# A change to a kernel

A Trainium2 kernel in raw Bass for eight cores. Each change is traced through the code before it is run; then its result is given, and at the end why.

## The inputs

From the reference program:

~~~python
D_MODEL = 1024
BATCH = 4
SEQ = 8192
DEPTH = 1
HEAD_DIM = 64
HEADS_PER_GROUP = 4
DILATED_PATTERNS = ((128, 1), (512, 4), (2048, 16))
N_GROUPS_A = 3
N_HEADS_A = N_GROUPS_A * HEADS_PER_GROUP
ATTN_WIDTH = N_HEADS_A * HEAD_DIM
ATTN_OUT_WIDTH = HEADS_PER_GROUP * HEAD_DIM
ALIBI_SPAN = 8.0
MASK_VALUE = -1e30
CONV_WIDTH = 768
CONV_K = 3
N_BRANCHES = 2
IN_COLS = 3 * ATTN_WIDTH + 3 * CONV_WIDTH + N_BRANCHES * D_MODEL
N_EXPERT_GROUPS = 4
EXPERTS_PER_GROUP = 8
N_EXPERTS = N_EXPERT_GROUPS * EXPERTS_PER_GROUP
TOP_K_WITHIN = 2
EXPERT_FF = 512
RMS_EPS = 1e-6
kernel_name = "hybrid_dilated_attn_shortconv_hmoe_encoder"
def setup_inputs(seed: int = 0) -> dict:
    key = jax.random.key(seed)
    ks = jax.random.split(key, 20)
    f32 = jnp.float32
    D = D_MODEL
    def nrm(k, shape, fan_in):
        return jax.random.normal(k, shape, f32) * (fan_in ** -0.5)
    return {
        "x": jax.random.normal(ks[0], (BATCH, SEQ, D), f32),
        "norm_mix_g": 1.0 + 0.02 * jax.random.normal(ks[1], (DEPTH, D), f32),
        "w_in": nrm(ks[2], (DEPTH, D, IN_COLS), D),
        "b_gate": 0.01 * jax.random.normal(ks[3], (DEPTH, N_BRANCHES * D), f32),
        "conv_w": nrm(ks[4], (DEPTH, CONV_K, CONV_WIDTH), CONV_K),
        "w_attn_out": nrm(ks[5], (DEPTH, ATTN_OUT_WIDTH, D), ATTN_OUT_WIDTH),
        "w_conv_out": nrm(ks[6], (DEPTH, CONV_WIDTH, D), CONV_WIDTH),
        "w_out": nrm(ks[7], (DEPTH, D, D), D),
        "norm_ffn_g": 1.0 + 0.02 * jax.random.normal(ks[8], (DEPTH, D), f32),
        "w_route_group": nrm(ks[9], (DEPTH, D, N_EXPERT_GROUPS), D),
        "b_route_group": 0.01 * jax.random.normal(ks[10], (DEPTH, N_EXPERT_GROUPS), f32),
        "w_route_expert": nrm(ks[11], (DEPTH, D, N_EXPERTS), D),
        "b_route_expert": 0.01 * jax.random.normal(ks[12], (DEPTH, N_EXPERTS), f32),
        "w1": nrm(ks[13], (DEPTH, N_EXPERTS, D, EXPERT_FF), D),
        "w3": nrm(ks[14], (DEPTH, N_EXPERTS, D, EXPERT_FF), D),
        "w2": nrm(ks[15], (DEPTH, N_EXPERTS, EXPERT_FF, D), EXPERT_FF),
        "norm_final_g": 1.0 + 0.02 * jax.random.normal(ks[16], (D,), f32),
    }
~~~

## The kernel

This version passes the check below. Parts that the changes do not touch are left out, as marked.

~~~python
import numpy as np
from contextlib import ExitStack
import concourse.bass as bass
import concourse.mybir as mybir
from concourse.bass_utils import run_bass_kernel_spmd
F32 = mybir.dt.float32
BF16 = mybir.dt.bfloat16
I32 = mybir.dt.int32
AF = mybir.ActivationFunctionType
ALU = mybir.AluOpType
AX = mybir.AxisListType
D = 1024
U = 2048
HALO = 1024
EXT = U + 2 * HALO
NT_EXT = EXT // 128
NT_OWN = U // 128
DIL = (1, 4, 16)
# ... lines 19 to 34 left out
def sl_(start, step, n=128):
    return slice(start, start + (n - 1) * step + 1, step)
# ... lines 37 to 39 left out
class Late:
    def __init__(self, fn):
        self.fn = fn
# ... lines 43 to 48 left out
class Buf:
    __slots__ = ("name", "w", "r", "sem", "cnt", "bar")
    def __init__(self, name, bar=True):
        self.name = name
        self.bar = bar
        self.w = None
        self.r = {}
        self.sem = None
        self.cnt = 0
class Sched:
    CE = ("pe", "act", "dve", "pool")
    ALL = ("pe", "act", "dve", "pool", "sp")
    def __init__(self, nc, es):
        self.nc = nc
        self.es = es
        self.prog = {e: [] for e in self.ALL}
        self.esem = {e: es.enter_context(nc.semaphore("es_" + e)) for e in self.CE}
        self.ecnt = {e: 0 for e in self.CE}
        self.waited = {e: {} for e in self.ALL}
        self.nsem = 0
        self.ninstr = 0
        self.dma_bufs = []
        self.semcache = {}
        self.regs = {}
    def _wait(self, eng, ev):
        if ev is None:
            return
        sem, val = ev
        if eng == "pe" and sem is self.esem["pe"]:
            return
        key = id(sem)
        if self.waited[eng].get(key, 0) >= val:
            return
        self.waited[eng][key] = val
        self.prog[eng].append(("w", None, sem, val))
    def _deps(self, eng, reads, writes):
        for b in reads:
            self._wait(eng, b.w)
        for b in writes:
            self._wait(eng, b.w)
            for ev in list(b.r.values()):
                self._wait(eng, ev)
    def _commit(self, ev, reads, writes):
        sem, val = ev
        for b in reads:
            b.r[id(sem)] = ev
# ... lines 95 to 97 left out
    def op(self, eng, fns, reads=(), writes=()):
        self._deps(eng, reads, writes)
        if not isinstance(fns, (list, tuple)):
            fns = [fns]
        calls = [f(REC) for f in fns]
        for c in calls[:-1]:
            self.prog[eng].append(("i", c, None, 0))
        self.ecnt[eng] += 1
        sem = self.esem[eng]
        self.prog[eng].append(("i", calls[-1], sem, 1))
        ev = (sem, self.ecnt[eng])
        self._commit(ev, reads, writes)
        self.ninstr += len(fns)
        return ev
    def dma(self, q, fn, reads=(), writes=(), sembuf=None):
        self._deps(q, reads, writes)
        b = sembuf
        if b.sem is None:
            if b.name in self.semcache:
                old = self.semcache[b.name]
                b.sem, b.cnt = old.sem, old.cnt
                self.dma_bufs.remove(old)
            else:
                b.sem = self.es.enter_context(self.nc.semaphore("ds%d" % self.nsem))
# ... lines 122 to 125 left out
        self.prog[q].append(("i", fn(REC), b.sem, 16))
        ev = (b.sem, b.cnt)
        self._commit(ev, reads, writes)
        return ev
    def replay(self, eng, e):
        for kind, c, sem, inc in self.prog[eng]:
            if kind == "w":
                e.wait_ge(sem, inc)
            elif kind == "f":
                c(e)
            else:
# ... lines 137 to 151 left out
                if sem is not None:
                    ins.then_inc(sem, inc)
    def reg(self, e, key, ap, hi, mod=1):
# ... lines 155 to 158 left out
    def run(self, eng, fn, reads=()):
        self._deps(eng, reads, ())
        self.prog[eng].append(("f", fn, None, 0))
    def barrier(self, engs=None, skip=()):
        engs = engs or self.ALL
        for e in engs:
            for x in self.CE:
                if self.ecnt[x] > 0:
                    self._wait(e, (self.esem[x], self.ecnt[x]))
        for b in self.dma_bufs:
            if b.bar and b not in skip:
                for e in engs:
                    self._wait(e, (b.sem, b.cnt))
def build_nc(NU):
    nc = bass.Bass("TRN2", target_bir_lowering=False)
    es_outer = ExitStack()
    with es_outer as es:
        S = Sched(nc, es)
        def din(name, shape):
            return nc.dram_tensor(name, list(shape), F32, kind="ExternalInput").ap()
        x_d = din("x", [NU, EXT, D])
# ... lines 180 to 197 left out
        abias_d = din("abias", [128, 3 * 2 * 4 * 128])
# ... lines 199 to 204 left out
        def sb(name, shape, dt):
            return es.enter_context(nc.sbuf_tensor(name, list(shape), dt))
        ident_bf = sb("ident_bf", [128, 128], BF16)
        ones_bf = sb("ones_bf", [128, 64], BF16)
        g1col = sb("g1col", [128, 8], F32)
        g2col = sb("g2col", [128, 8], F32)
# ... lines 211 to 225 left out
        arena = sb("arena", [128, ARENA // 4], F32)
        def view(off, shape, dt):
            n = 1
            for s_ in shape[1:]:
                n *= s_
            esz = 2 if dt == BF16 else 4
            nb = n * esz
            assert off % 4 == 0 and nb % 4 == 0 and off + nb <= ARENA, (off, nb)
            ap = arena[:, off // 4:(off + nb) // 4]
            if dt != F32:
                ap = ap.bitcast(dt)
            if len(shape) == 3:
                ap = ap.rearrange("p (a b) -> p a b", a=shape[1])
            elif len(shape) == 4:
                ap = ap.rearrange("p (a b c) -> p a b c", a=shape[1], b=shape[2])
            return ap
        KB = 1024
        banks = [es.enter_context(nc.psum_tensor("bank%d" % i, [128, 512], F32)) for i in range(8)]
        pb = [Buf("bank%d" % i) for i in range(8)]
# ... lines 245 to 253 left out
        S.dma("pool", lambda e: e.dma_start(out=ident_bf[:, :], in_=ident_d[:, :]), writes=[b_ident], sembuf=b_ident)
        def load_consts():
            for q, b, dst, src in (
                    ("sp", b_const, g1col[:, :], g1_d[:, :]),
                    ("sp", b_const, g2col[:, :], g2_d[:, :]),
                    ("sp", b_const, bgate[:, :], bg_d[:, :]),
                    ("sp", b_const, cwcol[:, :, :], cw_d.rearrange("p (c k) -> p c k", k=3)),
                    ("sp", b_const, br_bc[:, 0:4], brg_d.partition_broadcast(128)),
                    ("sp", b_const, br_bc[:, 4:36], bre_d.partition_broadcast(128)),
                    ("sp", b_const, kbias[:, :], kb_d[:, :]),
                    ("sp", b_const, rc[:, :], rc_d[:, :]),
                    ("pool", b_constp, wr_bf[:, :, 0:4], wrg_d.rearrange("(c p) n -> p c n", p=128)),
                    ("pool", b_constp, wr_bf[:, :, 4:36], wre_d.rearrange("(c p) n -> p c n", p=128))):
                S.dma(q, lambda e, dst=dst, src=src: e.dma_start(out=dst, in_=src), sembuf=b)
            for b in (b_const, b_constp):
                b.w = (b.sem, b.cnt)
        S.op("dve", [lambda e: e.memset(ones_bf[:, :], 1.0), lambda e: e.memset(mhalf[:, :], -0.5)], writes=[b_ones])
        def norm_sq(src_ap, src_bufs, sq_ap, sq_buf, si):
            st = b_stat[si % 64]
            ca = stat_a[:, si % 64:si % 64 + 1]
            S.op("act", lambda e: e.activation(out=sq_ap, in_=src_ap, func=AF.Square, accum_out=ca),
                 reads=src_bufs, writes=[sq_buf, st])
        def norm_rstd(si):
            st = b_stat[si % 64]
            ca = stat_a[:, si % 64:si % 64 + 1]
            cb = stat_b[:, si % 64:si % 64 + 1]
            cc = stat_c[:, si % 64:si % 64 + 1]
            S.op("pool", lambda e: e.tensor_scalar(out=cb, in0=ca, scalar1=1.0 / D, scalar2=1e-6, op0=ALU.mult, op1=ALU.add),
                 reads=[], writes=[st])
            S.op("pool", lambda e: e.tensor_tensor(out=cc, in0=cb, in1=mhalf[:, 0:1], op=ALU.pow), reads=[b_ones], writes=[st])
            return cc, st
        def norm_fin(src_ap, src_bufs, gcol, dst_ap, dst_buf, xn_ap, xn_buf, si, pbank, on_dve=False):
            st = b_stat[si % 64]
            cc = stat_c[:, si % 64:si % 64 + 1]
            if on_dve:
                S.op("dve", lambda e: e.tensor_scalar(out=xn_ap, in0=src_ap, scalar1=cc, scalar2=None, op0=ALU.mult),
                     reads=src_bufs + [st], writes=[xn_buf])
            else:
                S.op("act", lambda e: e.activation(out=xn_ap, in_=src_ap, func=AF.Identity, scale=cc),
                     reads=src_bufs + [st], writes=[xn_buf])
            pt = bank_bf(pbank)
            S.op("pe", [lambda e, c=c: e.transpose(out=pt[:, c, :], in_=xn_ap[:, c * 128:(c + 1) * 128], identity=ident_bf[:, :])
                        for c in range(8)], reads=[xn_buf, b_ident], writes=[pb[pbank]])
            S.op("dve", lambda e: e.tensor_tensor(out=dst_ap, in0=pt[:, :, :], in1=gcol[:, :].unsqueeze(2).to_broadcast([128, 8, 128]), op=ALU.mult),
                 reads=[pb[pbank], b_const], writes=[dst_buf])
        b_wb = Buf("wb", bar=False)
        pc = [0]
        def precast(n):
            if pc[0] >= 3 * NE:
                return
            S._wait("pool", (S.esem["pe"], S.ecnt["pe"]))
            while n > 0 and pc[0] < 3 * NE:
# ... lines 306 to 308 left out
                js = slice(j * 4096, (j + 1) * 4096)
                S.dma("pool", lambda e, ex=ex, js=js: e.dma_start(out=wb_d[ex][:, js], in_=wexp_d[ex][:, js]), sembuf=b_wb)
# ... lines 311 to 340 stand in the diff
            def load_qkv(g):
# ... lines 342 to 372 stand in the diff
            pTs = [view(A3 + i * KB, [128, 512], BF16) for i in range(NSL)]
            Ssb = [view(A3 + 4 * KB + i * 2 * KB, [128, 512], F32) for i in range(NSL)]
            b_pT = [Buf("pT%d" % i) for i in range(NSL)]
# ... lines 376 to 381 stand in the diff
            pbi = 0
            evac_i = 0
            for g in range(3):
                dil = DIL[g]
# ... lines 386 to 392 stand in the diff
                    if evac_i % 2 == 0:
                        S.op("act", lambda e: e.copy(out=dst, in_=src), reads=reads, writes=writes)
                    else:
                        S.op("dve", lambda e: e.tensor_copy(out=dst, in_=src), reads=reads, writes=writes)
                for c in range(2):
# ... lines 398 to 404 stand in the diff
                        S.op("act", lambda e: e.copy(out=q_sb[0:64, c, 0, tb * 512:(tb + 1) * 512], in_=banks[bk][0:64, :]), reads=[pb[bk]], writes=[b_q])
                        S.op("dve", lambda e: e.tensor_copy(out=q_sb[64:128, c, 1, tb * 512:(tb + 1) * 512], in_=banks[bk][64:128, :]), reads=[pb[bk]], writes=[b_q])
                precast(1)
# ... lines 408 to 420 stand in the diff
                for i0 in range(0, len(vlist), 2):
                    if i0 == 8:
                        precast(1)
                    bk = pbi % 4
                    pbi += 1
                    pair = vlist[i0:i0 + 2]
# ... lines 427 to 436 stand in the diff
                    evac(v_sb[:, vl0:vl0 + n, :], banks[bk][:, 0:256 * n].rearrange("p (a b) -> p a b", a=n), [pb[bk]], [b_v])
                if g + 1 < 3:
                    load_qkv(g + 1)
# ... lines 440 to 443 left out
                def emit_S(i):
                    r, j, kk = steps[i]
                    kt = j + kk
                    bk = 2 + (i % NSL)
                    ks = HALO + r + dil * (128 * kt - 64) - kbase
                    qs = r + dil * 128 * j
                    fns = []
# ... lines 451 to 455 left out
                    sl = i % NSL
# ... lines 457 to 462 left out
                def emit_rest(i):
                    r, j, kk = steps[i]
                    kt = j + kk
                    sl = i % NSL
                    vl = vt_local(g, r, kt)
                    nb = 6 + ((i // 2) % 2)
                    fns = []
                    for hp in range(2):
                        for h in (hp, 2 + hp):
                            fns.append(lambda e, h=h, hp=hp, nb=nb: e.matmul(
                                banks[nb][64 * hp:64 * hp + 64, (h // 2) * 128:(h // 2 + 1) * 128], lhsT=v_sb[:, vl, h * 64:(h + 1) * 64],
                                rhs=pTs[sl][:, h * 128:(h + 1) * 128], start=(kk == 0 and h == hp), stop=(kk == 1),
                                skip_group_check=True, tile_position=(0, 64 * hp)))
# ... lines 476 to 491 left out
                emit_S(2)
                for i in range(len(steps)):
# ... lines 494 to 500 stand in the diff
            ybT = view(A1, [128, 6, U], BF16)
            b_attn, b_yb = Buf("attn_T"), Buf("ybT")
            def attn_norm(tb):
                blk = slice(tb * 512, (tb + 1) * 512)
# ... lines 505 to 509 left out
            UW = U + 2
            cg_sb = [view(o, [128, 512], F32) for o in (A1 + 44 * KB + 512, A3 + 22 * KB)]
            cge = view(A1 + 46 * KB + 512, [128, 4], F32)
            c1_sb = [view(A1 + 24 * KB + i * 2 * KB, [128, 512], F32) for i in range(2)]
            u_sb = [view(A1 + 28 * KB + i * 8256, [128, UW], F32) for i in range(2)]
            b_cg = [Buf("cg%d" % i) for i in range(2)]
# ... lines 516 to 530 stand in the diff
                      writes=[b_bun[sl][2]], sembuf=b_bun[sl][2])
                S.dma("pool", lambda e: e.dma_start(out=wg_b[sl].rearrange("p a c n -> p (a c n)"), in_=wgt_d[dcol]),
                      writes=[b_bun[sl][0]], sembuf=b_bun[sl][0])
            def conv_in(c, tb, it):
                wv_ = wcv[c % 2]
# ... lines 536 to 542 stand in the diff
                                                      start=(dc == 0), stop=(dc == 7)) for dc in range(8)]
# ... lines 544 to 553 stand in the diff
                S.op("pe", mm(bC, 0, own, 0, 512), reads=[bwv] + hb, writes=[pb[bC]])
                S.op("act", lambda e: e.copy(out=cg_sb[ss], in_=banks[bA][:, :]), reads=[pb[bA]], writes=[b_cg[ss]])
                S.op("dve", lambda e: e.tensor_tensor(out=uu[:, 1 + tb * 512:513 + tb * 512], in0=cg_sb[ss], in1=banks[bB][:, :], op=ALU.mult),
                     reads=[b_cg[ss], pb[bB]], writes=[b_u[c % 2]])
            def conv_out(c, tb, it):
                ss = it % 2
                c1 = c1_sb[ss]
                uu = u_sb[c % 2]
# ... lines 562 to 564 left out
                S.op("dve", lambda e: e.scalar_tensor_tensor(out=c1, in0=uu[:, o + 1:o + 513], scalar=cwcol[:, c, 1:2], in1=c1, op0=ALU.mult, op1=ALU.add),
                     reads=[b_u[c % 2]], writes=[b_c1[ss]])
                S.op("dve", lambda e: e.scalar_tensor_tensor(out=c1, in0=uu[:, o + 2:o + 514], scalar=cwcol[:, c, 2:3], in1=c1, op0=ALU.mult, op1=ALU.add),
# ... lines 568 to 576 stand in the diff
            load_wcv(1)
            S.dma("pool", lambda e: e.dma_start(out=wout_sb.rearrange("p c n -> p (c n)"), in_=wout_d), writes=[b_wout], sembuf=b_wout)
            its = [(c, tb) for c in range(6) for tb in range(4)]
            for it, (c, tb) in enumerate(its):
                if tb == 1 and 1 <= c < 5:
                    load_wcv(c + 1)
                if c == 5 and tb in (0, 2):
                    load_bundle(tb // 2)
                conv_in(c, tb, it)
                if it > 0:
# ... lines 587 to 620 stand in the diff
                    S.op("pe", [lambda e, c=c: e.matmul(banks[bYB][:, :], lhsT=wco_b[sl][:, c, :], rhs=ybT[:, c, blk],
                                                        start=(c == 0), stop=(c == 5)) for c in range(6)],
# ... lines 623 to 632 stand in the diff
                    S.op("act", lambda e: e.activation(out=g1s, in_=banks[bG1][:, :], func=AF.Sigmoid, bias=bgate[:, 8 + dcol:9 + dcol]),
                         reads=[pb[bG1], b_const], writes=[b_gt[gs + 1]])
                    S.op("dve", lambda e: e.tensor_tensor(out=g0s, in0=g0s, in1=banks[bYA][:, :], op=ALU.mult),
# ... lines 636 to 673 stand in the diff
                norm_sq(acc[ot], [b_xin[ot]], sq4, b_sq4, ot)
                norm_rstd(ot)
            for ot in range(NT_OWN):
                if ot + 3 < NT_OWN:
                    p4_wout(ot + 3)
                if ot + 2 < NT_OWN:
                    norm_sq(acc[(ot + 2) % NXI], [b_xin[(ot + 2) % NXI]], sq4, b_sq4, ot + 2)
                    norm_rstd(ot + 2)
                p4_rest(ot)
                if ot >= 1:
# ... lines 684 to 693 stand in the diff
        w1v = view(KEEP, [128, T], F32)
        w2v = view(KEEP + 128, [128, T], F32)
# ... lines 696 to 699 left out
        off = [0, 0]
        def rv(shape, dt=F32):
# ... lines 702 to 705 left out
            if off[0] + nb > off[1]:
                off[0], off[1] = regions.pop(0)
            assert off[0] + nb <= off[1], (off, nb)
# ... lines 709 to 717 stand in the diff
        c4 = rc[:, 288:292]
        c8 = rc[:, 292:300]
# ... lines 720 to 763 left out
        cmp6 = rv([128, 5])
# ... lines 765 to 774 stand in the diff
        ring8 = arena[:, :].bitcast(mybir.dt.uint8)
        ring_at = lambda r, o, n: ring8[:, bass.ds(r + 2 * o, 2 * n)].bitcast(BF16)
        regs = {}
        def ring_load(j):
# ... lines 779 to 782 left out
            S.dma("sp", lambda e: e.dma_start(out=Late(lambda: ring_at(regs["ld"][1], 0, WROW)),
                                              in_=Late(lambda: wb_d[bass.ds(regs["ld"][0], 1)].rearrange("a p n -> p (a n)")),
                                              cond=Late(lambda: regs["ld"][2])),
                  reads=[b_wb], writes=[b_ring[j % RING]], sembuf=b_ring[j % RING])
        def gather(j):
            S.dma("pool", lambda e: e.indirect_dma_start(out=xg[j % NXG], out_offset=None, in_=xn_d,
                                                         in_offset=bass.IndirectOffsetOnAxis(ap=tok_i[:, j:j + 1], axis=0),
                                                         bounds_check=Late(lambda: NTOK - 1), oob_is_err=False),
                  reads=[b_tok], writes=[b_xg[j % NXG]], sembuf=b_xg[j % NXG])
        S.op("pool", [lambda e, i=i: e.memset(xg[i], 0.0) for i in range(NXG)], writes=b_xg)
        coarse = logits[:, :, 0:4]
        fine = logits[:, :, 4:36].rearrange("p t (g e) -> p t g e", g=4)
        LG = [b_log]
        def bc(ap, n):
# ... lines 797 to 860 left out
        dv(lambda e: e.tensor_reduce(out=q6, in_=cmp6, axis=AX.X, op=ALU.add))
        dv(lambda e: e.scalar_tensor_tensor(out=ek[:, 2:3], in0=q6, scalar=-float(RING), in1=ek[:, 2:3], op0=ALU.mult, op1=ALU.add))
        dv(lambda e: e.tensor_scalar(out=ek[:, 2:3], in0=ek[:, 2:3], scalar1=float(2 * WROW), scalar2=None, op0=ALU.mult))
        S.op("dve", lambda e: e.tensor_copy(out=tab_i, in_=ek), reads=[b_r], writes=[b_tab])
        S.barrier(("sp", "dve", "pool"))
        NEARLY = 3
        for j in range(NEARLY):
            ring_load(j)
        for hf in range(2):
            dv(lambda e, hf=hf: e.tensor_tensor(out=Sv[:, hf * 16:(hf + 1) * 16, :], in0=banks[hf][:, :].rearrange("p (t e) -> p t e", e=NE),
                                                in1=offs.unsqueeze(1).to_broadcast([128, 16, NE]), op=ALU.add), [pb[hf]])
# ... lines 872 to 910 left out
        dv(lambda e: e.tensor_tensor(out=w1v, in0=pg, in1=sg, op=ALU.mult), (), [b_gate])
# ... lines 912 to 918 stand in the diff
        hid = [view(o2 + 4 * KB + i * KB, [128, 512], BF16) for i in range(2)]
        b_hid = [Buf("hid%d" % i) for i in range(2)]
        hT2 = [view(o2 + 6 * KB + i * KB, [128, 4, 128], BF16) for i in range(2)]
        b_hT2 = [Buf("hT2%d" % i) for i in range(2)]
# ... lines 923 to 929 stand in the diff
            S.op("pe", [lambda e, c=c: e.transpose(out=pt[:, c, :], in_=xv[:, c * 128:(c + 1) * 128], identity=ident_bf[:, :]) for c in range(8)],
                 reads=[b_xg[j % NXG], b_ident], writes=[pb[0]])
            S.op("dve", lambda e: e.tensor_tensor(out=xT[j % 3], in0=pt[:, :, :], in1=g2col[:, :].unsqueeze(2).to_broadcast([128, 8, 128]), op=ALU.mult),
# ... lines 933 to 952 left out
        def m_down(j):
            for hf in range(2):
                bk = 4 + 2 * (j % 2) + hf
# ... lines 956 to 964 left out
            S.dma("pool", lambda e: e.indirect_dma_start(out=z_d, out_offset=bass.IndirectOffsetOnAxis(ap=tok2_i[:, j:j + 1], axis=0),
                                                         in_=ys[j % NYS], in_offset=None, bounds_check=Late(lambda: 2 * NTOK - 1), oob_is_err=False),
                  reads=[b_ys[j % NYS], b_tok], sembuf=b_ys[j % NYS])
# ... lines 968 to 986 left out
        S.barrier()
        gF = view(0, [128, D], F32)
        b_gF = Buf("gF")
        S.dma("sp", lambda e: e.dma_start(out=gF, in_=gf_d.partition_broadcast(128)), writes=[b_gF], sembuf=b_gF)
# ... lines 991 to 999 left out
        def c_load(t):
            i = t % NC_
            S.dma("sp", lambda e: e.dma_start(out=xrs[i], in_=x1_d[t * 128:(t + 1) * 128, :]), writes=[b_xr[i]], sembuf=b_xr[i])
            S.dma("sp", lambda e: e.dma_start(out=yas[i].rearrange("p k d -> p (k d)"), in_=z_d[t * 256:(t + 1) * 256, :].rearrange("(p k) d -> p (k d)", k=2)),
                  writes=[b_ya[i]], sembuf=b_ya[i])
# ... lines 1005 to 1015 left out
        for t in range(T):
            if t + 1 < T:
                c_add(t + 1)
            sl = t % 4
# ... lines 1020 to 1022 left out
            S.dma("sp", lambda e, t=t, sl=sl: e.dma_start(out=out_d[t * 128:(t + 1) * 128, :], in_=ost[sl]),
                  reads=[b_ost[sl]], sembuf=b_ost[sl])
            if t + NC_ - 1 < T:
                c_load(t + NC_ - 1)
        for b in S.dma_bufs:
            S._wait("sp", (b.sem, b.cnt))
# ... lines 1029 to 1058 left out
def key_bias(unit_start, seq_len):
    kb = np.zeros((128, NVT_ALL), dtype=np.float32)
    p = np.arange(128)
    for g in range(3):
        dil = DIL[g]
# ... lines 1064 to 1114 left out
        for uu in range(NU):
# ... lines 1116 to 1126 left out
    if NU not in _NC_CACHE:
# ... lines 1128 to 1146 left out
~~~

## The check

Each version is built for the chip and then run in the instruction-level simulator with its race detector on. The run must end, and the outputs must be finite and agree with the reference within bounds. A version can fail by a data race, a semaphore race, a deadlock, NaN or inf, wrong values, a read of memory that it has not written, or a refusal by the build. The simulator fills memory that was never written with NaN and refuses most reads of bytes that still belong to an earlier tile.

## Change 1, to the kernel above

~~~diff
--- before.py
+++ after.py
@@ -311,30 +311,48 @@
             b_wb.w = (b_wb.sem, b_wb.cnt)
         logits = view(198 * KB, [128, NTT, 36], F32)
         b_log = Buf("logits")
+        A1 = 64 * KB
+        A3 = 160 * KB
         NXS = 8
-        xts = [view(64 * KB + i * 4 * KB, [128, D], F32) for i in range(NXS)]
+        hT = view(0, [128, 8, EXT], BF16)
+        b_hT = [Buf("hT%d" % t) for t in range(8)]
         b_xt = [Buf("xt%d" % i) for i in range(NXS)]
-        late_st = []
-        def p1_dma(u, t):
-            S.dma("sp", lambda e: e.dma_start(out=xts[t % NXS], in_=x_d[u, t * 128:(t + 1) * 128, :]),
-                  writes=[b_xt[t % NXS]], sembuf=b_xt[t % NXS])
+        b_xn = [Buf("xn%d" % i) for i in range(4)]
+        b_sq = Buf("sq")
+        b_xin = [Buf("xin%d" % i) for i in range(7)]
+        b_xn4 = [Buf("xn4_%d" % i) for i in range(5)]
+        def zero_q(b):
+            z = view(A1, [128, 2, 2, U], BF16)
+            S.op("dve", lambda e: e.memset(z[64:128, :, 0, :], 0.0), writes=[b])
+            S.op("pool", lambda e: e.memset(z[0:64, :, 1, :], 0.0), writes=[b])
+        def hcol(u, c):
+            return (c + 2048 * u) % EXT
+        def hbuf(u, c0, n):
+            c = hcol(u, c0)
+            return b_hT[c // 512:(c + n - 1) // 512 + 1]
+        class P1:
+            def __init__(self, u, t0, tiles, xts, bxt, xns, bxn, sq, banks_, si0, dve_odd):
+                self.u, self.t0, self.n = u, t0, tiles
+                self.xts, self.bxt, self.xns, self.bxn, self.sq = xts, bxt, xns, bxn, sq
+                self.banks, self.si0, self.dve_odd = banks_, si0, dve_odd
+            def dma(self, i):
+                if i < self.n:
+                    xt, b, t, u = self.xts[i % len(self.xts)], self.bxt[i % len(self.xts)], self.t0 + i, self.u
+                    S.dma("sp", lambda e: e.dma_start(out=xt, in_=x_d[u, t * 128:(t + 1) * 128, :]), writes=[b], sembuf=b)
+            def stat(self, i):
+                if i < self.n:
+                    k = i % len(self.xts)
+                    norm_sq(self.xts[k], [self.bxt[k]], self.sq, b_sq, self.si0 + i)
+                    norm_rstd(self.si0 + i)
+            def fin(self, i):
+                k, m = i % len(self.xts), i % len(self.xns)
+                c = hcol(self.u, (self.t0 + i) * 128)
+                norm_fin(self.xts[k], [self.bxt[k]], g1col, hT[:, :, c:c + 128], b_hT[c // 512], self.xns[m], self.bxn[m],
+                         self.si0 + i, self.banks[i % len(self.banks)], on_dve=self.dve_odd and i % 2 == 1)
         for u in range(NU):
-            if u > 0:
-                S.barrier(skip=late_st)
-            hT = view(0, [128, 8, EXT], BF16)
-            b_hT = [Buf("hT%d" % t) for t in range(8)]
-            xns = [view(108 * KB + i * 2 * KB, [128, D], BF16) for i in range(2)]
-            b_xn = [Buf("xn%d" % i) for i in range(2)]
-            sq = view(124 * KB, [128, D], BF16)
-            b_sq = Buf("sq")
-            if u == 0:
-                for t in range(NXS - 1):
-                    p1_dma(u, t)
-                    if t == 3:
-                        load_consts()
             A1 = 64 * KB
             A3 = 160 * KB
-            wqkv = view(A1 + 48 * KB, [128, 3, 8, 256], BF16)
+            wqkv = view(A1 + 16 * KB, [128, 3, 8, 256], BF16)
             b_wqkv = [Buf("wqkv_%d" % j) for j in range(3)]
             ab_sb = view(A3 + 12 * KB, [128, 6, 512], F32)
             b_ab = Buf("abias")
@@ -342,31 +360,43 @@
                 for j in range(3):
                     S.dma("pool", lambda e, j=j, g=g: e.dma_start(out=wqkv[:, j, :, :].rearrange("p c n -> p (c n)"), in_=wqkv_d[g][j]),
                           writes=[b_wqkv[j]], sembuf=b_wqkv[j])
-            load_qkv(0)
             if u == 0:
+                p1 = P1(0, 0, NT_EXT, [view(128 * KB + i * 4 * KB, [128, D], F32) for i in range(NXS)], b_xt,
+                        [view(96 * KB + i * 2 * KB, [128, D], BF16) for i in range(4)], b_xn, view(104 * KB, [128, D], BF16), (0, 1, 2, 3), 0, True)
+                for t in range(NXS - 1):
+                    p1.dma(t)
+                    if t == 3:
+                        load_consts()
                 S.op("dve", lambda e: e.memset(ones_sq[:, :], 1.0), writes=[b_rc2])
-            for t in range(2):
-                norm_sq(xts[t], [b_xt[t]], sq, b_sq, t)
-                norm_rstd(t)
-            for t in range(NT_EXT):
-                if t + NXS - 1 < NT_EXT:
-                    p1_dma(u, t + NXS - 1)
-                if t + 2 < NT_EXT:
-                    norm_sq(xts[(t + 2) % NXS], [b_xt[(t + 2) % NXS]], sq, b_sq, t + 2)
-                    norm_rstd(t + 2)
-                norm_fin(xts[t % NXS], [b_xt[t % NXS]], g1col, hT[:, :, t * 128:(t + 1) * 128], b_hT[t // 4],
-                         xns[t % 2], b_xn[t % 2], t, t % 2, on_dve=(t % 2 == 1))
-                if t == NT_EXT - NXS:
-                    S.dma("sp", lambda e: e.dma_start(out=ab_sb, in_=abias_d.rearrange("p (a b) -> p a b", a=6)), writes=[b_ab], sembuf=b_ab)
-            S.barrier()
-            if u == 0:
+                b_q0 = Buf("q")
+                zero_q(b_q0)
+                for t in range(2):
+                    p1.stat(t)
+                for t in range(NT_EXT):
+                    p1.dma(t + NXS - 1)
+                    p1.stat(t + 2)
+                    p1.fin(t)
+                    if t == 8:
+                        S._wait("pool", (S.esem["pe"], S.ecnt["pe"]))
+                        load_qkv(0)
+                S.barrier()
                 S.op("dve", [lambda e: e.tensor_copy(out=Lb[:, :], in_=rc[:, 0:128]), lambda e: e.tensor_copy(out=iob[:, :], in_=rc[:, 128:256])],
                      reads=[b_const], writes=[b_rc2])
+            else:
+                b_wqkv = b_wqkv_next
+                S.barrier(skip=b_xin + b_xn4)
             q_sb = view(A1, [128, 2, 2, U], BF16)
-            k_sb = view(A1 + 16 * KB, [128, 2, EXT], BF16)
-            v_sb = view(A1 + 32 * KB, [128, 32, 256], BF16)
-            b_q, b_k, b_v = Buf("q"), Buf("k"), Buf("v")
-            S.op("dve", [lambda e: e.memset(q_sb[64:128, :, 0, :], 0.0), lambda e: e.memset(q_sb[0:64, :, 1, :], 0.0)], writes=[b_q])
+            k_sb = view(A1 + 28 * KB, [128, 2, EXT], BF16)
+            v_sb = view(A1 + 44 * KB, [128, 32, 256], BF16)
+            b_k, b_v = Buf("k"), Buf("v")
+            if u == 0:
+                b_q = b_q0
+            else:
+                b_q = Buf("q")
+                for b in b_xin:
+                    b_q.r[id(b.sem)] = (b.sem, b.cnt)
+                zero_q(b_q)
+            S.dma("sp", lambda e: e.dma_start(out=ab_sb, in_=abias_d.rearrange("p (a b) -> p a b", a=6)), writes=[b_ab], sembuf=b_ab)
             acc_od = view(128 * KB, [128, 4, U], F32)
             b_acc_od = Buf("acc_od")
             NSL = 4
@@ -376,6 +406,10 @@
             b_Ssb = [Buf("Ssb%d" % i) for i in range(NSL)]
             wcv = [view(A3 + 24 * KB + i * 6 * KB, [128, 3, 8, 128], BF16) for i in range(2)]
             b_wcv = [Buf("wcv%d" % i) for i in range(2)]
+            if u > 0:
+                for b in b_xin + b_xn4:
+                    for d in (b_k, b_wcv[0]):
+                        d.r[id(b.sem)] = (b.sem, b.cnt)
             def load_wcv(c):
                 S.dma("pool", lambda e: e.dma_start(out=wcv[c % 2].rearrange("p j c n -> p (j c n)"), in_=wcv_d[c]),
                       writes=[b_wcv[c % 2]], sembuf=b_wcv[c % 2])
@@ -386,7 +420,8 @@
                 bw = b_wqkv
                 kbase = HALO - 64 * dil
                 klen = U + 128 * dil
-                kblocks = [(kbase + o, min(512, klen - o)) for o in range(0, klen, 512)]
+                kcuts = [kbase, 2048, kbase + klen] if u > 0 else [kbase, kbase + klen]
+                kblocks = [(o, min(512, hi - o)) for lo, hi in zip(kcuts, kcuts[1:]) for o in range(lo, hi, 512)]
                 def evac(dst, src, reads, writes):
                     nonlocal evac_i
                     evac_i += 1
@@ -398,7 +433,7 @@
                     for tb in range(4):
                         bk = pbi % 4
                         pbi += 1
-                        t0 = HALO + tb * 512
+                        t0 = hcol(u, HALO + tb * 512)
                         S.op("pe", [lambda e, dc=dc, bk=bk, c=c, t0=t0: e.matmul(banks[bk][:, :], lhsT=wqkv[:, 0, dc, c * 128:(c + 1) * 128],
                                                                               rhs=hT[:, dc, t0:t0 + 512], start=(dc == 0), stop=(dc == 7))
                                     for dc in range(8)], reads=[bw[0], b_hT[t0 // 512]], writes=[pb[bk]])
@@ -408,13 +443,14 @@
                 for c in range(2):
                     if c == 1:
                         precast(1)
-                    for t0, kn in kblocks:
+                    for e0, kn in kblocks:
                         bk = pbi % 4
                         pbi += 1
+                        t0 = hcol(u, e0)
                         S.op("pe", [lambda e, dc=dc, bk=bk, c=c, t0=t0, kn=kn: e.matmul(banks[bk][:, 0:kn], lhsT=wqkv[:, 1, dc, c * 128:(c + 1) * 128],
                                                                               rhs=hT[:, dc, t0:t0 + kn], start=(dc == 0), stop=(dc == 7))
                                     for dc in range(8)], reads=[bw[1]] + b_hT[t0 // 512:(t0 + kn - 1) // 512 + 1], writes=[pb[bk]])
-                        evac(k_sb[:, c, t0 - kbase:t0 - kbase + kn], banks[bk][:, 0:kn], [pb[bk]], [b_k])
+                        evac(k_sb[:, c, e0 - kbase:e0 - kbase + kn], banks[bk][:, 0:kn], [pb[bk]], [b_k])
                 nkt = NVT[g] // dil
                 vlist = [(r, kt) for r in range(dil) for kt in range(nkt)]
                 precast(1)
@@ -427,10 +463,17 @@
                     fns = []
                     for pi, (r, kt) in enumerate(pair):
                         s0 = HALO + r + dil * (128 * kt - 64)
-                        for dc in range(8):
-                            fns.append(lambda e, dc=dc, bk=bk, pi=pi, s0=s0: e.matmul(
-                                banks[bk][:, pi * 256:(pi + 1) * 256], lhsT=hT[:, dc, sl_(s0, dil)],
-                                rhs=wqkv[:, 2, dc, :], start=(dc == 0), stop=(dc == 7)))
+                        if u > 0 and s0 < 2048 <= s0 + 127 * dil:
+                            parts = [(hcol(u, s0), 0, 64), (hcol(u, s0 + 64 * dil), 64, 64)]
+                            assert s0 + 63 * dil < 2048 <= s0 + 64 * dil
+                        else:
+                            parts = [(hcol(u, s0), 0, 128)]
+                        for h0, po, pn in parts:
+                            kw = {} if pn == 128 else dict(tile_position=(0, po), skip_group_check=True)
+                            for dc in range(8):
+                                fns.append(lambda e, dc=dc, bk=bk, pi=pi, h0=h0, po=po, pn=pn, kw=kw: e.matmul(
+                                    banks[bk][po:po + pn, pi * 256:(pi + 1) * 256], lhsT=hT[:, dc, sl_(h0, dil, pn)],
+                                    rhs=wqkv[:, 2, dc, :], start=(dc == 0), stop=(dc == 7), **kw))
                     S.op("pe", fns, reads=[bw[2]] + b_hT, writes=[pb[bk]])
                     vl0 = vt_local(g, pair[0][0], pair[0][1])
                     n = len(pair)
@@ -494,7 +537,7 @@
                     if i + 3 < len(steps):
                         emit_S(i + 3)
                     emit_rest(i)
-                    if i % 10 == 9:
+                    if i % 8 == 7:
                         precast(1)
             S.barrier()
             attn_T = view(A3, [128, 2, U], BF16)
@@ -516,15 +559,16 @@
             b_cge = Buf("cge")
             b_u = [Buf("u%d" % i) for i in range(2)]
             b_c1 = [Buf("c1_%d" % i) for i in range(2)]
-            bo = [A3 + 8 * KB, A3 + 15 * KB, A3 + 24 * KB, A3 + 31 * KB]
-            b_bun = [[Buf("bun%d_%d" % (i, j)) for j in range(3)] for i in range(4)]
+            NBU = 3
+            bo = [A3 + 8 * KB, A3 + 15 * KB, A3 + 24 * KB]
+            b_bun = [[Buf("bun%d_%d" % (i, j)) for j in range(3)] for i in range(NBU)]
             wg_b = [view(o, [128, 2, 8, 128], BF16) for o in bo]
             wao_b = [view(o + 4 * KB, [128, 2, 128], BF16) for o in bo]
             wco_b = [view(o + 4 * KB + 512, [128, 6, 128], BF16) for o in bo]
             wout_sb = view(A1 + 47 * KB, [128, 8, D], BF16)
             b_wout = Buf("wout")
             def load_bundle(dcol):
-                sl = dcol % 4
+                sl = dcol % NBU
                 S.dma("pool", lambda e: e.dma_start(out=wao_b[sl].rearrange("p c n -> p (c n)"), in_=wao_d[dcol]),
                       writes=[b_bun[sl][1]], sembuf=b_bun[sl][1])
                 S.dma("pool", lambda e: e.dma_start(out=wco_b[sl].rearrange("p c n -> p (c n)"), in_=wco_d[dcol]),
@@ -536,7 +580,7 @@
                 bwv = b_wcv[c % 2]
                 ss = it % 2
                 bA, bB, bC = ss, 2 + ss, 4 + ss
-                t0 = HALO + tb * 512
+                t0 = hcol(u, HALO + tb * 512)
                 hb = [b_hT[t0 // 512]]
                 def mm(bk, j, rhs_of, c0, c1):
                     return [lambda e, dc=dc: e.matmul(banks[bk][:, c0:c1], lhsT=wv_[:, j, dc, :], rhs=rhs_of(dc),
@@ -544,10 +588,14 @@
                 own = lambda dc: hT[:, dc, t0:t0 + 512]
                 uu = u_sb[c % 2]
                 if tb == 0:
-                    edge = lambda dc: hT[:, dc, HALO - 1:HALO + U + 1:U + 1]
-                    S.op("pe", mm(6, 1, edge, 0, 2) + mm(6, 2, edge, 2, 4), reads=[bwv, b_hT[1], b_hT[6]], writes=[pb[6]])
+                    cl, cr = hcol(u, HALO - 1), hcol(u, HALO + U)
+                    c0_, st_ = min(cl, cr), abs(cr - cl)
+                    edge = lambda dc: hT[:, dc, c0_:c0_ + st_ + 1:st_]
+                    S.op("pe", mm(6, 1, edge, 0, 2) + mm(6, 2, edge, 2, 4), reads=[bwv, b_hT[cl // 512], b_hT[cr // 512]], writes=[pb[6]])
                     S.op("act", lambda e: e.copy(out=cge[:, 0:2], in_=banks[6][:, 0:2]), reads=[pb[6]], writes=[b_cge])
-                    S.op("dve", lambda e: e.tensor_tensor(out=uu[:, 0:UW:UW - 1], in0=cge[:, 0:2], in1=banks[6][:, 2:4], op=ALU.mult),
+                    il = 0 if cl < cr else 1
+                    S.op("dve", [lambda e: e.tensor_tensor(out=uu[:, 0:1], in0=cge[:, il:il + 1], in1=banks[6][:, 2 + il:3 + il], op=ALU.mult),
+                                 lambda e: e.tensor_tensor(out=uu[:, UW - 1:UW], in0=cge[:, 1 - il:2 - il], in1=banks[6][:, 3 - il:4 - il], op=ALU.mult)],
                          reads=[b_cge, pb[6]], writes=[b_u[c % 2]])
                 S.op("pe", mm(bA, 1, own, 0, 512), reads=[bwv] + hb, writes=[pb[bA]])
                 S.op("pe", mm(bB, 2, own, 0, 512), reads=[bwv] + hb, writes=[pb[bB]])
@@ -568,9 +616,8 @@
                      reads=[b_u[c % 2]], writes=[b_c1[ss]])
                 S.op("dve", lambda e: e.tensor_tensor(out=ybT[:, c, o:o + 512], in0=c1, in1=banks[4 + ss][:, :], op=ALU.mult),
                      reads=[b_c1[ss], pb[4 + ss]], writes=[b_yb])
-            NXI = 11
-            b_xin = [Buf("xin%d" % i) for i in range(NXI)]
-            acc = [view(128 * KB + i * 4 * KB, [128, D], F32) for i in range(8)] + [view(96 * KB + i * 4 * KB, [128, D], F32) for i in range(3)]
+            NXI = 7
+            acc = [view(o * KB, [128, D], F32) for o in (96, 100, 104, 64, 68, 72, 76)]
             def load_xin(ot):
                 S.dma("sp", lambda e: e.dma_start(out=acc[ot % NXI], in_=x_d[u, HALO + ot * 128:HALO + (ot + 1) * 128, :]),
                       writes=[b_xin[ot % NXI]], sembuf=b_xin[ot % NXI])
@@ -587,34 +634,48 @@
                     conv_out(*its[it - 1], it - 1)
                 if 4 <= it < 8:
                     attn_norm(it - 4)
-                if it % 2 == 1 and it < 22:
+                if it % 2 == 1:
                     precast(1)
             conv_out(*its[-1], len(its) - 1)
             S.barrier()
-            def mcol(tok):
-                return tok if tok < 1024 else 3072 + (tok - 1024)
+            mrg = view(128 * KB, [128, 8, U], BF16)
+            if u + 1 < NU:
+                xm = [view((96 + 4 * i) * KB, [128, D], F32) for i in range(3)]
+                xs_ = [view(o * KB, [128, D], BF16) for o in (108, 182)]
+                sqm = view(191 * KB, [128, D], BF16)
+                p1 = P1(u + 1, 16, 8, xm, b_xt[0:3], xs_, b_xn[0:2], sqm, (7,), 32, False)
+                for i in range(3):
+                    p1.dma(i)
             b_mrg = [Buf("mrg%d" % i) for i in range(4)]
             gts = [view(A1 + 24 * KB + i * 2 * KB, [128, 512], F32) for i in range(4)]
             b_gt = [Buf("gt%d" % i) for i in range(4)]
             it4 = 0
             load_bundle(2)
             for dcol in range(8):
-                sl = dcol % 4
-                if dcol + 3 < 8:
-                    load_bundle(dcol + 3)
+                sl = dcol % NBU
+                if 2 <= dcol + 2 < 8 and dcol > 0:
+                    load_bundle(dcol + 2)
                 for tb in range(4):
-                    if tb % 2 == 1:
+                    if tb == 1 or (tb == 3 and dcol < 4):
                         precast(1)
-                    if tb == 2:
-                        for ot in ((dcol, dcol + 8) if dcol < NXI - 8 else (dcol,)):
-                            load_xin(ot)
                     blk = slice(tb * 512, (tb + 1) * 512)
-                    oblk = slice(HALO + tb * 512, HALO + (tb + 1) * 512)
-                    mc = mcol(tb * 512)
-                    ps = 4 * (it4 % 2)
+                    ob0 = hcol(u, HALO + tb * 512)
+                    oblk = slice(ob0, ob0 + 512)
                     gs = 2 * (it4 % 2)
+                    bYA, bYB, bG0, bG1 = [(4 * it4 + i) % 7 for i in range(4)]
+                    if u + 1 < NU and it4 < 24:
+                        if it4 % 3 == 0:
+                            p1.stat(it4 // 3)
+                        if it4 % 3 == 2:
+                            p1.fin(it4 // 3)
+                            p1.dma(it4 // 3 + 3)
+                    if it4 in (26, 28, 30):
+                        k = (it4 - 26) // 2
+                        if u + 1 < NU:
+                            for ev in [b_xt[k].w] + list(b_xt[k].r.values()):
+                                b_xin[k].r[id(ev[0])] = ev
+                        load_xin(k)
                     it4 += 1
-                    bYA, bYB, bG0, bG1 = ps, ps + 1, ps + 2, ps + 3
                     S.op("pe", [lambda e, h=h: e.matmul(banks[bYA][:, :], lhsT=wao_b[sl][:, h, :], rhs=attn_T[:, h, blk],
                                                         start=(h == 0), stop=(h == 1)) for h in range(2)],
                          reads=[b_bun[sl][1], b_attn], writes=[pb[bYA]])
@@ -623,10 +684,10 @@
                          reads=[b_bun[sl][2], b_yb], writes=[pb[bYB]])
                     S.op("pe", [lambda e, dc=dc: e.matmul(banks[bG0][:, :], lhsT=wg_b[sl][:, 0, dc, :], rhs=hT[:, dc, oblk],
                                                           start=(dc == 0), stop=(dc == 7)) for dc in range(8)],
-                         reads=[b_bun[sl][0], b_hT[2 + tb]], writes=[pb[bG0]])
+                         reads=[b_bun[sl][0], b_hT[ob0 // 512]], writes=[pb[bG0]])
                     S.op("pe", [lambda e, dc=dc: e.matmul(banks[bG1][:, :], lhsT=wg_b[sl][:, 1, dc, :], rhs=hT[:, dc, oblk],
                                                           start=(dc == 0), stop=(dc == 7)) for dc in range(8)],
-                         reads=[b_bun[sl][0], b_hT[2 + tb]], writes=[pb[bG1]])
+                         reads=[b_bun[sl][0], b_hT[ob0 // 512]], writes=[pb[bG1]])
                     g0s, g1s = gts[gs], gts[gs + 1]
                     S.op("act", lambda e: e.activation(out=g0s, in_=banks[bG0][:, :], func=AF.Sigmoid, bias=bgate[:, dcol:dcol + 1]),
                          reads=[pb[bG0], b_const], writes=[b_gt[gs]])
@@ -636,38 +697,42 @@
                          reads=[pb[bYA]], writes=[b_gt[gs]])
                     S.op("dve", lambda e: e.tensor_tensor(out=g1s, in0=g1s, in1=banks[bYB][:, :], op=ALU.mult),
                          reads=[pb[bYB]], writes=[b_gt[gs + 1]])
-                    S.op("dve", lambda e: e.tensor_tensor(out=hT[:, dcol, mc:mc + 512], in0=g0s, in1=g1s, op=ALU.add),
+                    S.op("dve", lambda e: e.tensor_tensor(out=mrg[:, dcol, blk], in0=g0s, in1=g1s, op=ALU.add),
                          reads=[b_gt[gs], b_gt[gs + 1]], writes=[b_mrg[tb]])
             S.barrier()
             h2T = [view(A3 + i * 2 * KB, [128, 8, 128], BF16) for i in range(3)]
             b_h2T = [Buf("h2T%d" % i) for i in range(3)]
-            xns4 = [view(A3 + 6 * KB + i * 2 * KB, [128, D], BF16) for i in range(3)]
-            sq4 = view(A3 + 16 * KB, [128, D], BF16)
-            b_xn4 = [Buf("xn4_%d" % i) for i in range(3)]
-            b_sq4 = Buf("sq4")
+            xns4 = [view(o * KB, [128, D], BF16) for o in (184, 186, 188, 193, 195)]
+            sq4 = view(191 * KB, [128, D], BF16)
+            b_sq4 = b_sq
             def p4_wout(ot):
-                mc = mcol(ot * 128)
                 for half in range(2):
                     bk = (ot % 2) * 2 + half
                     hs = slice(half * 512, (half + 1) * 512)
-                    S.op("pe", [lambda e, dcol=dcol: e.matmul(banks[bk][:, :], lhsT=hT[:, dcol, mc:mc + 128],
+                    S.op("pe", [lambda e, dcol=dcol: e.matmul(banks[bk][:, :], lhsT=mrg[:, dcol, ot * 128:(ot + 1) * 128],
                                                               rhs=wout_sb[:, dcol, hs], start=(dcol == 0), stop=(dcol == 7))
                                 for dcol in range(8)], reads=[b_mrg[ot // 4], b_wout], writes=[pb[bk]])
                     S.op("dve", lambda e: e.tensor_tensor(out=acc[ot % NXI][:, hs], in0=banks[bk][:, :], in1=acc[ot % NXI][:, hs], op=ALU.add),
                          reads=[pb[bk]], writes=[b_xin[ot % NXI]])
             def p4_rest(ot):
-                i = ot % 3
-                norm_fin(acc[ot % NXI], [b_xin[ot % NXI]], g2col, h2T[i], b_h2T[i], xns4[i], b_xn4[i], ot, 4 + ot % 2)
+                i = ot % 5
+                norm_fin(acc[ot % NXI], [b_xin[ot % NXI]], g2col, h2T[ot % 3], b_h2T[ot % 3], xns4[i], b_xn4[i], ot, 4 + ot % 2)
                 r0 = u * U + ot * 128
                 S.dma("sp", lambda e: e.dma_start(out=xn_d[r0:r0 + 128, :], in_=xns4[i]), reads=[b_xn4[i]], sembuf=b_xn4[i])
                 S.dma("sp", lambda e: e.dma_start(out=x1_d[r0:r0 + 128, :], in_=acc[ot % NXI]), reads=[b_xin[ot % NXI]], sembuf=b_xin[ot % NXI])
             def p4_router(ot):
-                bk = 6 + (ot % 2)
+                bk = 7
                 S.op("pe", [lambda e, dc=dc: e.matmul(banks[bk][:, 0:36], lhsT=h2T[ot % 3][:, dc, :], rhs=wr_bf[:, dc, :],
                                                       start=(dc == 0), stop=(dc == 7)) for dc in range(8)],
                      reads=[b_h2T[ot % 3], b_constp], writes=[pb[bk]])
                 S.op("dve", lambda e: e.tensor_tensor(out=logits[:, u * NT_OWN + ot, :], in0=banks[bk][:, 0:36], in1=br_bc[:, :], op=ALU.add),
                      reads=[pb[bk], b_const], writes=[b_log])
+            for ot in range(3, NXI):
+                load_xin(ot)
+            if u + 1 < NU:
+                p1 = P1(u + 1, 24, 8, [view((166 + 4 * i) * KB, [128, D], F32) for i in range(4)], b_xt[0:4], xs_, b_xn[0:2], sqm, (6,), 40, False)
+                for i in range(4):
+                    p1.dma(i)
             for ot in range(3):
                 p4_wout(ot)
             for ot in range(2):
@@ -684,10 +749,16 @@
                     p4_router(ot - 1)
                 if ot >= 1 and ot + NXI - 1 < NT_OWN:
                     load_xin(ot + NXI - 1)
-                if u + 1 < NU and 6 <= ot < 6 + NXS - 1:
-                    p1_dma(u + 1, ot - 6)
+                if u + 1 < NU:
+                    if ot % 2 == 0:
+                        p1.stat(ot // 2)
+                    else:
+                        p1.fin(ot // 2)
+                        p1.dma(ot // 2 + 4)
+                    if ot == 6:
+                        b_wqkv = b_wqkv_next = [Buf("wqkv_%d" % j) for j in range(3)]
+                        load_qkv(0)
             p4_router(NT_OWN - 1)
-            late_st = b_xin + b_xn4
         assert pc[0] == 3 * NE
         T = NTT
         KEEP = 196 * KB
@@ -709,9 +780,9 @@
             v = view(off[0], shape, dt)
             off[0] += nb
             return v
-        regions = [(72 * KB, 111 * KB), (120 * KB, 174 * KB)]
+        regions = [(128 * KB, 160 * KB), (80 * KB, 92 * KB), (92 * KB, 128 * KB), (160 * KB, 178 * KB)]
         NXG = 4
-        xg = [view(174 * KB + i * 2 * KB, [128, D], BF16) for i in range(NXG)]
+        xg = [view(184 * KB + i * 2 * KB, [128, D], BF16) for i in range(NXG)]
         b_xg = [Buf("xg%d" % i, bar=False) for i in range(NXG)]
         iota = rc[:, 128:256]
         j128 = rc[:, 256:288]
@@ -765,10 +836,13 @@
         q6 = rv([128, 1])
         slot_f = rv([128, 2, T])
         slot_i = rv([128, 2, T], I32)
+        while regions[0][0] < 92 * KB:
+            regions.pop(0)
         off[0] = off[1]
         Boh = rv([128, T, 128], BF16)
         Aoh = rv([128, T, 3, NTK], BF16)
         Boh2 = rv([128, T, 128], BF16)
+        off[0] = off[1]
         Aoh2 = rv([128, T, 3, NTK], BF16)
         b_ring = [Buf("ring%d" % i, bar=False) for i in range(RING)]
         WB = 2 * WROW
@@ -912,7 +986,7 @@
         dv(lambda e: e.tensor_tensor(out=w2v, in0=pg, in1=w1v, op=ALU.subtract), (), [b_gate])
         S.barrier()
         o2 = RING * WROW * 2
-        xT = [view(182 * KB + i * 2 * KB, [128, 8, 128], BF16) for i in range(3)]
+        xT = [view(168 * KB + i * 2 * KB, [128, 8, 128], BF16) for i in range(3)]
         b_xT = [Buf("xT%d" % i) for i in range(3)]
         sas = [view(o2 + i * 2 * KB, [128, 512], F32) for i in range(2)]
         b_sa = [Buf("sa%d" % i) for i in range(2)]
@@ -923,7 +997,7 @@
         NYS = 4
         ys = [view(o2 + 8 * KB + i * 4 * KB, [128, D], F32) for i in range(NYS)]
         b_ys = [Buf("ys%d" % i) for i in range(NYS)]
-        assert o2 + 24 * KB <= 174 * KB
+        assert o2 + 24 * KB <= 168 * KB
         def m_xT(j):
             pt = bank_bf(0)
             xv = xg[j % NXG]
~~~

### Trace

1. Hunks in order.
 - P1 prologue: buffers hoisted out of the unit loop; `hcol` makes hT circular; new class `P1`; `zero_q` split over dve and pool.
 - Unit head: wqkv to 80–92 KB, k_sb to 92–108, v_sb to 108–124; `b_wqkv_next`; barrier with `skip=b_xin + b_xn4`; extra readers placed on b_q, b_k and b_wcv[0].
 - k blocks cut at 2048; v tiles split 64+64 with `tile_position`.
 - precast cadence changed; three bundles; conv edge reordered.
 - acc in 7 slots (96, 100, 104, 64, 68, 72, 76 KB); mrg at 128–160.
 - Merge: banks rotate mod 7, bank 7 goes to P1. P4: xns4 at 184, 186, 188, 193, 195 KB, sq4 at 191, router on bank 7, P1 on bank 6, load_qkv(0) at ot 6.
 - Routing: regions reordered, xg at 184–192, xT at 168.

2. Ring of hT. Unit 1 column c is stored at (c+2048)%4096. Its tiles 0–15 are unit 0's tiles 16–31 if the two units are adjacent in one sequence. The line assigning units is left out, but 16 units over 8 cores fits. Merge P1 (t0=16) writes columns 0–1023, while unit 0's gates read 1024–3071. The second P1 (t0=24) writes 1024–2047 after a barrier, when the matmuls read mrg. No overlap.

3. k and v in unit 1. For g=0, kbase=960: blocks 512, 512, 64, then from column 0 again. Each stays inside the ring. For v, g=0 kt=8 has s0=1984: 1984+63=2047, 1984+64=2048, so the assert holds. For g=1 kt=2, s0=1792+r: +252 gives 2044+r≤2047 and +256 gives at least 2048. For g=2, s0=r ends at r+2032≤2047, no split. The split outputs occupy partitions 0–63 and 64–127, separate quadrants; `start` clears bits only on the quadrants written, as the Trainium skill's PSUM page says, and each group ends before the next starts. The output start selects the column tile and matches `(0, po)`. Legal.

4. Conv edge. Unit 0: cl=1023, cr=3072, step 2049, il=0. Unit 1: cl=3071, cr=1024, step 2047, il=1. Left then takes cge[1] and bank column 3; right takes cge[0] and column 2. Correct.

5. Does `assert pc[0] == 3 * NE` still hold? Steps per group are 32, giving 4 calls; with the q, k, v and i0==8 calls that is 8, so 24 over three groups. Conv gives 12, merge 8+4=12. Total 48 per unit, 96 for two. The old count was 21+11+16=48. Same.

6. Merge memory. ybT 64–88, gts 88–96, xm 96–108, xs_ 108–110 and 182–184, wout 111–127, mrg 128–160, attn_T 160–168, bundles 168–174, 175–181, 184–190, sqm 191–193: disjoint. Banks `(4 * it4 + i) % 7` are four distinct values under 7; P1 has 7. Bundle 3 is loaded at dcol=1 into slot 0 and waits for its PE reader through b_bun. load_xin(0..2) overwrites xm; the lines copying `b_xt[k].w` and its readers into `b_xin[k].r` order it. fin(7) was emitted at it4=23, before 26.

7. P4 memory. h2T 160–166, P1 inputs 166–182, xs_ 182–184, xns4 184–190 and 193–197, sq 191–193, acc 64–80 and 96–108, wqkv 80–92. Disjoint, and logits start at 198. load_xin(7) at ot=1 reuses slot 0, whose x1 store was issued at ot=0 with b_xin[0] as a read; it waits. P1: stat at even ot, fin and dma(+4) at odd; ot=15 runs fin(7). Banks 0–3, 4–5, 6, 7 are separate.

8. Unit 1 start skips pending stores out of acc and xns4. q_sb (64–80) waits through b_q.r; the pool half of zero_q waits on the dve half, which has waited. k_sb covers 96–108 through b_k.r, and wcv[0] (184–190) through its own list. wcv[1] is loaded after a full barrier. ab_sb at 172–184 covers only P1 buffers, whose ACT and PE users the barrier includes. Closed.

9. Routing after the last unit. What still uses the new regions? mrg at 128–160 is read by PE for p4_wout(15), and DVE adds that PSUM result, so later DVE writes follow it. 80–92 is idle in unit 1. `off[0] = off[1]`, behind `while regions[0][0] < 92 * KB`, keeps Boh, Aoh and Boh2 out of 80–92.

10. xg is different: `xg = [view(184 * KB + i * 2 * KB` spans 184–192. It lies on xns4 slots 0, 1, 2 (184, 186, 188), and xg[3] at 190–192 overlaps sq4. The first writer is `S.op("pool", [... e.memset(xg[i], 0.0) ...], writes=b_xg)`. The b_xg are fresh, so `_deps` adds no wait. Tile 15 uses i=15%5=0: ACT writes 184–186 in norm_fin, PE transposes it, and SP stores it with `reads=[b_xn4[i]]`.

11. What has pool waited for by then? Its last unit work is norm_rstd(15), emitted at ot=13 and waiting only for norm_sq(15) on ACT. That covers sq4, since it is the last square. norm_fin(13), (14), (15) come later on ACT, and the xn_d store of tile 15 later still. The printed `S.barrier(("sp", "dve", "pool"))` comes after the memset. The old xg (174–182) missed the old xns4 (166–172) and met only the old sq4 (176–178), which the norm_rstd wait covered. So the move creates a new overlap.

12. Could an unseen barrier close it? A few lines after `w2v` and some among the rv calls are left out, so it is possible. The shape of the code speaks against it: with a full barrier there, the later sp/dve/pool barrier would have little to order, and the regions would not need to move off acc. On the printed lines nothing orders the memset after ACT's write or the store's read.

13. Later tail. xT 168–174 starts at o2+24 KB, with `assert o2 + 24 * KB <= 168 * KB`. w1v at 196 KB meets xns4[4] (195–197), but is written after the partial barrier. No further fault.

14. Weighing: the ring, splits, banks and counts hold. The one exposed place is the pool memset of xg over xns4 slot 0 at 184 KB, unordered with ACT, PE and the SP store of tile 15. The race detector would be expected to report it; a barrier in the omitted lines is the remaining route to a pass. The forecast is a data race.

Verdict before the run: it fails with a data race (chance of passing: 42 in 100).

### Result

The version failed with a data race.

~~~text
RaceCondition: Single-core race (core 0)
WRITE(arena) without proper synchronization with prior op READ(arena) that updates ds35 to 112, but this WRITE only waited on ds35 >= 96. The prior op is SDMA packets on HWDGE queue of SP (qSPDynamicHW) engines 0,1,2,3,4,5,6,7,8,9,10,11,12,13,14,15 (#142 on engine 0).
Prior Instruction I-32870 :  SP DMACopy out=[dt.bfloat16@xn_rows_set+3407872:[[1024, 128], [1, 1024]]] in=[dt.bfloat16@arena_set+94208:[[103680, 128], [1, 1024]]] queue=qSPDynamicHW mode=Copy oob_is_err=True cce_op=AluOpType.bypass single_packet=False ant_dge_precooked=True  update:S[ds35]+=16
Current Instruction I-31086 :  PL Memset out=[dt.bfloat16@arena_set+94208:[[103680, 128], [1, 1024]]] mode=Const constant=0 
~~~

## Trying a fix

Step 10 found this. bfloat16 offset 94208 is byte 188416, 184 KB: `xg[0]` on xns4 slot 0. Row 3407872/1024 = 3328 is unit 1's tile 10, the slot's seventh store, hence 112. `b_xg` must inherit the events of `b_xn4[0:3]`, including tile 15's store.

~~~diff
--- before.py
+++ after.py
@@ -864,5 +864,5 @@
                                                          bounds_check=Late(lambda: NTOK - 1), oob_is_err=False),
                   reads=[b_tok], writes=[b_xg[j % NXG]], sembuf=b_xg[j % NXG])
-        S.op("pool", [lambda e, i=i: e.memset(xg[i], 0.0) for i in range(NXG)], writes=b_xg)
+        S.op("pool", [lambda e, i=i: e.memset(xg[i], 0.0) for i in range(NXG)], writes=b_xg + b_xn4[0:3])
         coarse = logits[:, :, 0:4]
         fine = logits[:, :, 4:36].rearrange("p t (g e) -> p t g e", g=4)
~~~

The memset now waits for the last ACT writes, PE transposes and SP stores of slots 0, 1 and 2; on ds35 the count is 128, which includes 112. `xg[3]` over sq4 keeps its order through `norm_rstd(15)`. Those stores need nothing later from pool, so no cycle forms, and no space is added. The remaining risk is a left-out early write by DVE over xns4 slot 4 near 196 KB or over acc. A pass is likely. Chance of passing: 80 in 100.

The patched version passed the check.

The run confirms that the wait closes the race and that no second fault shows in the simulator; the patched version was not run on a chip. The patch cures the fault and keeps the whole move of `xg`. It gives up the memset's overlap with the last stores out of `xns4` slots 0 to 2. Another place to mend is the memset's position: behind `S.barrier(("sp", "dve", "pool"))`, which already waits for those stores.

## Why change 1 failed

The rule comes from `_deps`: an op adds waits only for the events on the Bufs it names, so a write on fresh Bufs adds none for earlier users of the same bytes. It is ordered only after what its engine's earlier waits already cover. Here that reached `ds35 >= 96`: `norm_rstd(15)` waited for `norm_sq(15)` on ACT, which comes after `norm_fin` of tile 10, and that had waited for the store of tile 5. The store of tile 10 takes the count to 112 and was not covered.

A chip is exposed too (not run): the DMA page of the Trainium skill makes the full completion semaphore the ordering, so zeros can reach `xn_d`. In the kernel before the change `xg` (174–182) was disjoint from `xns4` (166–172).

The trace in hindsight. The forecast was right, and for the right cause. Steps 10 and 11 decided it. One clause of step 9 is too wide: 80–92 KB is idle only in unit 1's P4, since `wqkv` fills it and `ybT` and `gts` use parts of it earlier in that unit. Its conclusion stands. The trace chose tile 15's store; the message names tile 10's, on the same slot. Steps 10 and 11 left out that stores of tiles 10, 11 and 12 may also be in flight, since norm_sq(15) waits for none of them. Tile 15's pair is unordered as well, by the printed code. Step 12 rested on omitted lines and a guess; the result settles that no unseen wait covers this store. Step 2 took the unit assignment from omitted lines; the patched version's pass supports it.

To carry over. When a scratch buffer is moved onto memory of an earlier phase under fresh dependency records, list the last reads and writes of those bytes by every engine and DMA. Check that the new buffer's first write, even an initialising memset, is ordered after each of them, by its own wait or through waits already made. Where that wait is on a DMA's own semaphore, it must be for its full count.
